# A change to a kernel

A Trainium2 kernel in raw Bass. Each change is traced through the code before it is run; then its result is given, and at the end why.

## The inputs

From the reference program:

~~~python
D_MODEL = 1024
BATCH = 1
SEQ = 256
DEPTH = 2
HEAD_DIM = 64
RET_DIM = D_MODEL // 4
RET_HEADS = RET_DIM // HEAD_DIM
RET_CHUNK = 128
SSD_DIM = D_MODEL // 2
SSD_HEADS = SSD_DIM // HEAD_DIM
SSD_GROUPS = 2
SSD_STATE = 64
SSD_CONV = 4
SSD_CHUNK = 128
SSD_CONV_DIM = SSD_DIM + 2 * SSD_GROUPS * SSD_STATE
SWA_DIM = D_MODEL // 4
SWA_HEADS = SWA_DIM // HEAD_DIM
SWA_KV_HEADS = 2
SWA_KV_DIM = SWA_KV_HEADS * HEAD_DIM
WINDOW = 128
REL_BUCKETS = 32
REL_MAX_DIST = WINDOW
MIX_DIM = RET_DIM + SSD_DIM + SWA_DIM
IN_SIZES = (RET_DIM, RET_DIM, RET_DIM, RET_DIM,
            SSD_DIM, SSD_CONV_DIM, SSD_HEADS,
            SWA_DIM, SWA_KV_DIM, SWA_KV_DIM)
IN_DIM = sum(IN_SIZES)
D_FF = 2816
N_EXPERTS = 8
TOP_K = 2
D_FF_EXPERT = 3584
N_DENSE = (DEPTH + 1) // 2
N_MOE = DEPTH // 2
DEEPNORM_ALPHA = (2 * DEPTH) ** 0.25
DEEPNORM_BETA = (8 * DEPTH) ** -0.25
LN_EPS = 1e-5
CHUNK = 64
N_MEM = 256
MLSTM_HEADS = 4
MLSTM_WIDTH = D_MODEL
QKV_BLOCK = 4
MLSTM_CONV = 4
def setup_inputs(seed=0):
    out = dict(first_inputs(seed))
    for name, value in second_inputs(seed + 1).items():
        if name != "x":
            out[name + "_2"] = value
    return out
def setup_inputs(seed=0):
    import zlib
    import numpy as np
    out = dict(_drawn_inputs(seed))
    spreads = {}
    factors = {'conv_b': 3.517,
     'ssd_norm_w': 2.783,
     'sinks': 7.304,
     'router_b': 4.965,
     'ml_conv_b_2': 3.308,
     'ml_norm_g_2': 6.043,
     'ml_skip_2': 8.0,
     'cv_ln_g_2': 4.883,
     'cv_ln_b_2': 5.718,
     'cv_b_pw_2': 3.518,
     'norm_x_2': 8.0,
     'norm_mem_2': 8.0,
     'norm_ffn_2': 2.706,
     'ffn_b_up_2': 2.691,
     'ffn_dw_b_2': 2.776,
     'final_norm_2': 2.786}
    for name, (base, spread) in spreads.items():
        noise = np.random.default_rng([zlib.crc32(name.encode()), seed]).standard_normal(out[name].shape)
        drawn = base * np.exp(spread * noise) if base else spread * noise
        out[name] = __import__('jax').numpy.asarray(drawn.astype(out[name].dtype))
    for name, factor in factors.items():
        out[name] = (out[name] * factor).astype(out[name].dtype)
    return out
~~~

## The kernel

This version passes the check below. Parts that the changes do not touch are left out, as marked.

~~~python
import math
import numpy as np
import concourse.bass as bass
from concourse import mybir
from contextlib import ExitStack
F32 = mybir.dt.float32
F32R = mybir.dt.float32r
I32 = mybir.dt.int32
ACT = mybir.ActivationFunctionType
ALU = mybir.AluOpType
AX = mybir.AxisListType.X
AP = bass.AP
D = 1024
S = 256
# ... lines 15 to 25 left out
C_ID, C_INV, C_ONE, C_TRI, C_NEG, C_SW = 0, 128, 160, 288, 416, 672
C_DEC, C_BD, C_LOW, C_IOT, C_HOT = 800, 1824, 1856, 1920, 2048
C_N = 2048 + 384
def constants():
    c = np.zeros((128, C_N), np.float64)
# ... lines 31 to 52 left out
    for b in range(32):
        c[b, C_HOT:C_HOT + 384] = ok & (bucket == b)
    c[32, C_HOT:C_HOT + 384] = np.where(ok, 0.0, NEG)
# ... lines 56 to 148 left out
class Signal:
    def __init__(self, sem, unit=1):
        self.sem, self.unit, self.n, self.total, self.at = sem, unit, 0, 0, {}
    def up(self, *step):
        self.n += self.unit
        self.total = max(self.total, self.n)
        if step:
            assert self.at.setdefault(step, self.n) == self.n, step
        return self.sem, self.unit
# ... lines 158 to 161 left out
    def all(self):
        return self.sem, max(self.total, 1)
# ... lines 164 to 174 left out
def emit_program(nc, ctx, A, out):
# ... lines 176 to 187 left out
    CST = sb("CST", [128, C_HOT])
    PC = sb("PC", [128, 12 * 128])
    AR = sb("AR", [128, ARENA])
# ... lines 191 to 196 left out
    PS = ctx.enter_context(nc.psum_tensor("PS", [128, 8, 512], F32))
    ident = CST[:, C_ID:C_ID + 128]
    ones = CST[:, C_ONE:C_ONE + 128]
# ... lines 200 to 229 left out
    relb = sm(4)
# ... lines 231 to 233 left out
    cst0, cst, hot, xin, small = sig("cst0", 16), sig("cst", 16), sig("hot", 16), sig("xin", 16), sig("small", 16)
    par0, par, par_late = sig("par0", 16), sig("par", 16), sig("par_late", 16)
# ... lines 236 to 245 left out
    pe_front, act_front, dve_front = sig("pe_front"), sig("act_front"), sig("dve_front")
# ... lines 247 to 259 left out
    PR = ar(0, 2, 128)
    PR2 = lambda i: AR[:, (128 * i if i < 8 else 15360 + 128 * i):(128 * i if i < 8 else 15360 + 128 * i) + 128]
    HOT = ar(1152, 384)
    SROW, ONER, POSF = AR[0:1, 256:336], AR[0:1, 384:512], AR[0:1, 768:1024]
    POSI = AR[0:1, 512:768].bitcast(I32)
    pc_at, row_dmas, late_dmas, at_row, late_at = {}, [], [], 0, None
    for names, r, src in rows:
        if names[0] == "norm_mix0":
            late_at = at_row
# ... lines 269 to 272 left out
        while o < r:
            tile_row = at_row + o - (late_at or 0)
            p0 = tile_row % 128
            k = min(r - o, 128 - p0)
            if late_at is None:
                row_dmas.append((tile_row // 128, PR[p0:p0 + k, tile_row // 128, :], src[o:o + k, :]))
# ... lines 279 to 282 left out
    assert 128 < late_at <= 256 and 1024 < at_row - late_at <= 1280 and at_row <= 12 * 128
    late_n = at_row - late_at
# ... lines 285 to 302 left out
    ring, slot_of, before, held = [0, 1], [], [], {}
# ... lines 304 to 334 left out
    def load(s, i):
# ... lines 336 to 342 left out
        if i == CH["mf"][0]:
            s.wait_ge(*mem_out.all())
# ... lines 345 to 481 left out
    def turn(t, parts):
        for d, s_ in parts:
            n = s_.shape[0]
            z = t.transpose(d, s_, ident[0:n, 0:n])
        return z
    XF = ar(0, 8, 256)
    def pe_to_fm(t, tag, src, banks, half=None, order=(0, 1, 2, 3), ready=None):
        for n, cp in enumerate(order):
# ... lines 490 to 496 left out
            turn(t, [(PS[:, b, 256 * ci + 128 * tt:256 * ci + 128 * tt + 128],
                      src[:, tt, 128 * (2 * cp + ci):128 * (2 * cp + ci) + 128])
                     for ci in range(2) for tt in range(2)]).then_inc(*pe_fm.up(tag, cp))
    def keep_clock(t, bank, n):
        for _ in range(n):
            t.matmul(PS[:, bank, 0:256], ident, CST[:, C_ONE:C_ONE + 256], start=True, stop=True)
    def pe_rows_to_fm(t, tag, src, half, free=None, spare=5, amid=None):
        for tt in range(2):
# ... lines 505 to 508 left out
            for cp in range(4):
# ... lines 510 to 515 left out
                z = turn(t, [(PS[:, cp, 256 * ci + 128 * tt:256 * ci + 128 * tt + 128],
# ... lines 517 to 539 left out
    def act_fm_biased(a, tag, banks, func, scale, bias, cols=XF, amid=None):
        for cp in range(4):
# ... lines 542 to 544 left out
            for ci in range(2):
                c = 2 * cp + ci
                z = a.activation(cols[:, c, :], fm_bank(banks, cp, ci), func, bias=bias(c), scale=scale(c))
# ... lines 548 to 606 left out
    ADA, ADA_OF, ADA_SUM = [], {}, ((0, 0, 16), (0, 16, 16), (0, 32, 8), (1, 0, 16), (1, 16, 16), (1, 32, 16), (0, 40, 8))
# ... lines 608 to 635 left out
    def ada_load(s, m):
        n, parts, sl, slot, prev, _ = ADA[m]
        l, q, _ = ADA_SUM[n]
# ... lines 639 to 647 left out
    def ada_step(v, m):
        n, parts, sl, slot, _, before_ = ADA[m]
        v.wait_ge(*ada_in[sl](m))
        for i, (k, c0, cols) in enumerate(parts):
            o, src = SUMMED[n][:, c0:c0 + cols], slot[:, cols * i:cols * i + cols]
            if k == 0:
                if n in SAME_SUM:
                    v.wait_ge(*pe_ada("turned", SAME_SUM[n]))
                v.wait_ge(*dve_front("c"))
                z = v.tensor_scalar(o, src, pcol("c", 0), None, ALU.mult)
            else:
                v.wait_ge(*(dve_ada.last() if i else dve_ada("step", before_)))
                z = v.scalar_tensor_tensor(o, src, pcol("c", k), o, ALU.mult, ALU.add)
            z.then_inc(*(dve_ada.up("step", m) if i + 1 == len(parts) else dve_ada.up()))
    FCOL = ar(2304, 512)
    def pe_front_step(t, m):
        _, parts, sl, slot, _, _ = ADA[m]
        t.wait_ge(*ada_in[sl](m))
        if m == 0:
            t.wait_ge(*dve_front("c"))
        for half, bank in ((0, 7), (1, 3)):
            for j in range(4):
                z = t.matmul(PS[32 * j:32 * j + 32, bank, 0:256], view(PC[:, m:m + 1], [0, 32]),
                             slot[:, 512 * j + 256 * half:512 * j + 256 * half + 256], start=(m == 0), stop=(m == 7))
        z.then_inc(*pe_ada.up("front", m))
    def pe_front_turn(t):
        t.wait_ge(*act_front("fcol"))
        t.wait_ge(*dve_front("fcol"))
        turn(t, [(PS[:, 7, 128 * n:128 * n + 128], FCOL[:, 128 * n:128 * n + 128]) for n in range(4)]).then_inc(
            *pe_ada.up("fturned"))
    def act_front_columns(a):
        a.wait_ge(*pe_ada("front", 7))
        a.activation(FCOL[:, 0:256], PS[:, 7, 0:256], ACT.Copy).then_inc(*act_front.up("fcol"))
    def dve_front_columns(v):
        v.wait_ge(*pe_ada("front", 7))
        v.tensor_copy(FCOL[:, 256:512], PS[:, 3, 0:256]).then_inc(*dve_front.up("fcol"))
    def dve_front_sum(v):
        v.wait_ge(*pe_ada("fturned"))
        v.tensor_tensor(MOD[:, 0, 0:16].rearrange("p (j n) -> p j n", j=4), view(PS[:, 7, 0:1], [32, 4], [128, 4]),
                        pcols("b_ada0", 16).rearrange("p (j n) -> p j n", j=4), ALU.add).then_inc(*dve_ada.up())
        v.wait_ge(*dve_ada.last())
        v.tensor_scalar(MOD[:, 0, 8:16], MOD[:, 0, 8:16], 1.0, None, ALU.add).then_inc(*dve_ada.up("mod", 0))
    def pe_ada_sum(t, n, bank):
        t.wait_ge(*dve_ada("step", ADA_OF[n]))
        for j in range(ADA_SUM[n][2]):
            z = t.matmul(PS[:, bank, j:j + 128], SUMMED[n][:, 128 * j:128 * j + 128], ones, start=True, stop=True)
        z.then_inc(*pe_ada.up("sum", n))
    def pe_ada_groups(t, n, bank):
        w = 32 * ADA_SUM[n][2]
        t.wait_ge(*dve_ada("step", ADA_OF[n]))
        for j in range(4):
            z = t.matmul(PS[32 * j:32 * j + 32, bank, 0:w], ones[:, 0:32], SUMMED[n][:, w * j:w * j + w], start=True,
                         stop=True)
        z.then_inc(*pe_ada.up("sum", n))
    def act_ada_groups(a, n, bank):
        w = 32 * ADA_SUM[n][2]
        a.wait_ge(*pe_ada("sum", n))
        a.activation(SUMMED[n][:, 0:w], PS[:, bank, 0:w], ACT.Copy).then_inc(*act_res.up("adacols", n))
    def pe_ada_turn(t, n, bank):
        t.wait_ge(*act_res("adacols", n))
        turn(t, [(PS[:, bank, 128 * b:128 * b + 128], SUMMED[n][:, 128 * b:128 * b + 128])
                 for b in range(ADA_SUM[n][2] // 4)]).then_inc(*pe_ada.up("turned", n))
    def dve_ada_sum(v, n, bank):
        l, q0, r = ADA_SUM[n]
        if n in (0, 2):
            v.wait_ge(*pe_ada("sum", n))
            z = v.tensor_tensor(MOD[:, l, q0:q0 + r], PS[:, bank, 0:r], pcols(f"b_ada{l}", r, q0), ALU.add)
        else:
            v.wait_ge(*pe_ada("turned", n))
            z = v.tensor_tensor(MOD[:, l, q0:q0 + r].rearrange("p (j b) -> p j b", j=4),
                                view(PS[:, bank, 0:1], [32, 4], [128, r // 4]),
                                pcols(f"b_ada{l}", r, q0).rearrange("p (j b) -> p j b", j=4), ALU.add)
        for q in (8, 16, 32, 40):
            if q0 <= q < q0 + r:
                z.then_inc(*dve_ada.up())
                v.wait_ge(*dve_ada.last())
                z = v.tensor_scalar(MOD[:, l, q:q + 8], MOD[:, l, q:q + 8], 1.0, None, ALU.add)
        z.then_inc(*dve_ada.up("mod", n))
    def sp_front(s):
        s.dma_start(CST[:, 0:C_ONE], A["cst"][:, 0:C_ONE]).then_inc(*cst0.up())
        for m in range(8):
            ada_load(s, m)
            if m == 3:
                s.dma_start(ones, A["cst"][:, C_ONE:C_ONE + 128]).then_inc(*one_in.up())
    def sp_rows(s):
        for k in range(2):
            s.dma_start(X[:, k, :], A["x"][0, 128 * k:128 * k + 128, :]).then_inc(*xin.up())
    def sp_tables(s):
        s.dma_start(CST[:, C_TRI:C_HOT], A["cst"][:, C_TRI:C_HOT]).then_inc(*cst.up())
    def pe_front_program(t):
# ... lines 738 to 769 stand in the diff
    kk = ar(2112, 2, 32)
    turns = ar(2176, 2, 32)
    RB = ar(4352, 4, 384)
    scr = nc.dram_tensor("scr_bias", [4, 128, 384], F32)
    def act_front_program(a):
# ... lines 775 to 780 stand in the diff
                       (A["ml_b_gate_2"], 16)):
            a.dma_start(SROW[:, o:o + n], AP(src.tensor, src.offset, [[n, 1], [1, n]])).then_inc(*small.up())
            o += n
# ... lines 784 to 792 stand in the diff
        a.activation(posf, PS[:, 2, 128:130], ACT.Copy)
        a.activation(view(dtb, [1, 80]), PS[:, 2, 0:80], ACT.Copy).then_inc(*act_front.up("small"))
        a.wait_ge(*act_front.last())
# ... lines 796 to 804 stand in the diff
    def act_rotary(a):
        a.wait_ge(*pool_mix("angle"))
        a.activation(SIN, ang, ACT.Sin).then_inc(*act_front.up("sin"))
        a.activation(COS, ang, ACT.Sin, scale=0.5).then_inc(*act_front.up("cos"))
    def act_bias_out(a):
        a.wait_ge(*act_front("bias", 3))
        a.dma_start(scr[:].rearrange("h p n -> p h n"), RB).then_inc(*bias_out.up())
    def act_bias_in(a):
        a.wait_ge(*bias_out.all())
        scr0 = scr[0, 0:1, 0:1]
        for h in range(4):
            a.dma_start(BT[:, h, :], AP(scr0.tensor, h * 128 * 384 + 127, [[383, 128], [1, 256]])).then_inc(*bias_in.up())
    def pool_rotary(g):
        g.wait_ge(*act_front("small"))
        g.wait_ge(*cst0.all())
        for k in range(2):
            z = g.tensor_scalar(ang[:, k, :], CST[:, C_INV:C_INV + 32], posf[:, k:k + 1], None, ALU.mult)
        z.then_inc(*pool_mix.up())
        g.wait_ge(*pool_mix.last())
        magic = 12582912.0
        g.tensor_scalar(kk, ang, 1.0 / (2 * math.pi), magic, ALU.mult, ALU.add).then_inc(*pool_mix.up())
        g.wait_ge(*pool_mix.last())
        g.tensor_scalar(kk, kk, magic, None, ALU.subtract).then_inc(*pool_mix.up())
        c1 = 6.28125
        c2 = float((np.array([2 * math.pi - c1], np.float32).view(np.uint32) & np.uint32(0xFFFFF000)).view(np.float32)[0])
        for cc in (c1, c2, 2 * math.pi - c1 - c2):
            g.wait_ge(*pool_mix.last())
            g.tensor_scalar(turns, kk, cc, None, ALU.mult).then_inc(*pool_mix.up())
            g.wait_ge(*pool_mix.last())
            g.tensor_tensor(ang, ang, turns, ALU.subtract).then_inc(*pool_mix.up())
        g.wait_ge(*pool_mix.last())
        g.tensor_scalar(ang, ang, math.pi, -math.pi, ALU.min, ALU.max).then_inc(*pool_mix.up("angle"))
    def dve_front_program(v):
        v.memset(ONER, 1.0)
        v.memset(relb[0:64, :], 1.0).then_inc(*dve_front.up("ones"))
        v.wait_ge(*pe_front("c"))
        v.tensor_copy(PC[:, 0:8], PS[:, 3, 0:8]).then_inc(*dve_front.up("c"))
        v.wait_ge(*small.all())
        v.tensor_copy(POSF, POSI).then_inc(*dve_front.up("posrow"))
        dve_front_columns(v)
        split_lo(v)
        v.wait_ge(*act_front("param", 0))
        dve_front_sum(v)
        split_lo_half(v, 0)
    def dve_cosine(v):
        v.wait_ge(*act_front("cos"))
        v.tensor_tensor(COS, COS, COS, ALU.mult).then_inc(*dve_front.up())
        v.wait_ge(*dve_front.last())
        v.tensor_scalar(COS, COS, -2.0, 1.0, ALU.mult, ALU.add).then_inc(*dve_front.up("rotary"))
    def act_late_params(a, n):
        if n == 0:
            a.wait_ge(*dve_fm(("f", 0), "lo", 3))
            a.dma_start(WR[:, :, :], A["router_w"][0].rearrange("(c p) n -> p c n", p=128)).then_inc(*misc.up())
        for dst, src in late_dmas[n::7]:
            a.dma_start(dst, src).then_inc(*par_late.up())
    def pe_late_params(t, g):
        if g == 0:
            t.wait_ge(*par_late.all())
        if g == 2:
            t.wait_ge(*act_front("late", 0))
        turn(t, [(PS[:, 2 + g % 2, 128 * (i - 4 * g):128 * (i - 4 * g) + r], PR2(i)[0:r, :])
                 for i in range(4 * g, min(4 * g + 4, 10)) for r in (min(128, late_n - 128 * i),)]).then_inc(
            *pe_front.up("late", g))
    def act_late_columns(a, parts):
        for g in parts:
            o, n = late_at + 512 * g, min(512, late_n - 512 * g)
            a.wait_ge(*pe_front("late", g))
            a.activation(PC[:, o:o + n], PS[:, 2 + g % 2, 0:n], ACT.Copy).then_inc(*act_front.up("late", g))
    def pe_rows(t, tag, cols, bank=0):
        for h in range(2):
            turn(t, [(PS[:, bank + h, 128 * c:128 * c + 128], view(cols[:, 4 * h + c:4 * h + c + 1], [0, 128]))
                     for c in range(4)]).then_inc(*pe_res.up("rows", tag, h))
    def act_rows(a, tag, dst, bank=0):
        for h in range(2):
            a.wait_ge(*pe_res("rows", tag, h))
            a.activation(dst[:, 512 * h:512 * h + 512], PS[:, bank + h, :], ACT.Copy).then_inc(*act_res.up("rows", tag, h))
    LNR = ar(2048, 2, 1024)
    GB = ar(4096, 1024)
    TT = ar(0, 2, 1024)
    LG1, LB1 = ar(8960, 1024), ar(13056, 1024)
# ... lines 885 to 951 left out
    def pe_mixer1(t, l):
        if l == 0:
            t.wait_ge(*xin.all())
            t.wait_ge(*act_front("bias", 3))
# ... lines 956 to 962 left out
        def turn_x(c):
            if c > 1:
                t.wait_ge(*act_mix("xs", l, c - 2))
            turn(t, [(PS[:, 4 + c % 2, 128 * tt:128 * tt + 128], XC1[:, c, 128 * tt:128 * tt + 128])
                     for tt in range(2)]).then_inc(*pe_mix.up("xs", l, c))
        def turn_qk(cp):
            t.wait_ge(*dve_mix("lg", l, 2 * cp))
            turn(t, [(PS[:, 6 + cp, 256 * ci + 128 * tt:256 * ci + 128 * tt + 128],
# ... lines 971 to 994 left out
        def decay(h):
# ... lines 996 to 999 left out
            t.matmul(PS[:, b, 128:256], col(0), ones, start=True, stop=False)
            t.matmul(PS[:, b, 128:256], col(1), tri, start=False, stop=True).then_inc(*pe_mix.up("e8", l, h))
        def turn_probs(h):
# ... lines 1003 to 1009 left out
            turn(t, [(PS[:, b, 128 * i:128 * i + 128], LG[:, h, 128 * i:128 * i + 128]) for i in range(3)]).then_inc(
# ... lines 1011 to 1031 left out
        def turn_dt():
            t.wait_ge(*act_ev(f"in{l}dt", 0))
            turn(t, [(PS[:, 3, 8 * k:8 * k + 8], FDT[0:8, 128 * k:128 * k + 128]) for k in range(2)]).then_inc(
# ... lines 1035 to 1048 left out
        t.wait_ge(*cst.all())
        t.matmul(PS[:, 3, 0:8], tri, AA[:, 0:8], start=True, stop=True)
        t.matmul(PS[:, 3, 8:16], ones, AA[:, 0:8], start=True, stop=False)
# ... lines 1052 to 1062 left out
        turn(t, [(PS[:, 2, 128 * k:128 * k + 128], FV[:, 128 * k:128 * k + 128]) for k in range(2)]).then_inc(
# ... lines 1064 to 1112 left out
        def turn_mix(cp):
            t.wait_ge(*dve_mix(("swa", "retout", "ssd", "ssd")[cp], l))
            turn(t, [(PS[:, MIX_BANKS[cp], 256 * ci + 128 * tt:256 * ci + 128 * tt + 128],
# ... lines 1116 to 1167 left out
    def act_mixer1(a, l):
# ... lines 1169 to 1180 left out
        def ev_xs(c):
            a.wait_ge(*pe_mix("xs", l, c))
            if l and c == 0:
                a.wait_ge(*mem_out.all())
# ... lines 1185 to 1254 left out
        for h in range(4):
            a.activation(LG[:, h, 0:128], LG[:, h, 0:128], ACT.Exp, bias=ng[:, h:h + 1], accum_out=den[:, h:h + 1])
            z = a.activation(LG[:, h, 128:384], LG[:, h, 128:384], ACT.Exp, bias=ng[:, 4 + h:5 + h],
# ... lines 1258 to 1295 left out
    def dve_mixer1(v, l):
# ... lines 1297 to 1343 left out
        def rotate():
# ... lines 1345 to 1348 left out
            v.wait_ge(*dve_front("rotary"))
            v.wait_ge(*act_front("sin"))
# ... lines 1351 to 1374 left out
        v.wait_ge(*act_front("alog"))
# ... lines 1376 to 1388 left out
        v.wait_ge(*bias_in.all())
# ... lines 1390 to 1575 left out
    def pe_memory(t):
        t.wait_ge(*dve_two("normed", 1, "mem"))
        t.wait_ge(*act_res("rows", (0, 1), 1))
        for cp in range(4):
            if cp > 1:
                t.wait_ge(*act_front("late", (1, 2)[cp - 2]))
            turn(t, [(PS[:, MEM_BANKS[cp], 256 * ci + 128 * tt:256 * ci + 128 * tt + 128],
# ... lines 1583 to 1753 left out
    def pe_router(t):
# ... lines 1755 to 1759 left out
        def turn_rows(tt):
            for cp in range(4):
# ... lines 1762 to 1765 left out
                turn(t, [(PS[:, cp, 256 * ci + 128 * tt:256 * ci + 128 * tt + 128],
# ... lines 1767 to 1781 left out
        t.wait_ge(*misc.all())
# ... lines 1783 to 1788 left out
        t.matmul(PS[:, 1, 8:16], ones, RK[:, 0, :], start=True, stop=False)
        t.matmul(PS[:, 1, 8:16], tri, RK[:, 1, :], start=False, stop=True)
        t.matmul(PS[:, 1, 16:24], ones, RK[:, 0, :], start=True, stop=False)
        t.matmul(PS[:, 1, 16:24], ones, RK[:, 1, :], start=False, stop=True).then_inc(*pe_moe.up("ranked"))
        pe_key_part(t, i, cols, 5, 1, range(4, 8)).then_inc(*used.up(i))
    def act_router(a):
        a.wait_ge(*dve_res("combined", 1, 0))
        for tt in range(2):
            for cp in range(2 * tt, 4):
                a.wait_ge(*pe_moe("xf", tt, cp))
                for ci in range(2):
                    c = 2 * cp + ci
                    z = a.activation(XFR[:, c, 128 * tt:128 * tt + 128], PS[:, cp, 256 * ci + 128 * tt:256 * ci + 128 * tt + 128],
                                     ACT.Identity, bias=HSH[:, c:c + 1], scale=HSC[:, c:c + 1])
# ... lines 1803 to 1901 left out
    def pool_slots(g):
        g.wait_ge(*slots_clear.all())
# ... lines 1904 to 1925 left out
    def pe_turn_slots(t, x, half):
        t.wait_ge(*(dve_moe("gather", x, 0) if half else dve_moe("gather", x - 1, 1)))
        t.wait_ge(*slots_in[half](x))
        turn(t, [(PS[:, 7, 128 * c:128 * c + 128], SLOTS[0][:, 128 * c:128 * c + 128] if half == 0 else
# ... lines 1930 to 1948 left out
    def act_scaled_bias(a):
        a.wait_ge(*bias_row.all())
        a.activation(LB1, LB1, ACT.Copy, scale=ALPHA).then_inc(*act_moe.up("bias"))
# ... lines 1952 to 1955 left out
    def dve_scaled_bias(v, k):
        v.wait_ge(*act_moe("bias"))
# ... lines 1958 to 1993 left out
    def pe_turn(t, x):
        t.wait_ge(*dve_moe("gather", 7, 1))
        turn(t, [(PS[:, 7, 128 * k:128 * k + 128], PP[:, x % 2, k, :]) for k in range(2)]).then_inc(*pe_moe.up("turn", x))
    def act_turn(a, x):
        a.wait_ge(*pe_moe("turn", x))
        a.activation(PPT[:, :], PS[:, 7, 0:256], ACT.Copy).then_inc(*act_moe.up("turn", x))
    def scatter_bank(x, q):
        return q if x == 7 else 7
    def pe_scatter(t, x, q):
        k, ns = q // 2, slice(512 * (q % 2), 512 * (q % 2) + 512)
        if q == 0 or (x, q) == (7, 1):
            t.wait_ge(*dve_moe("ylo", x, q if x == 7 else 1))
            t.wait_ge(*act_moe("turn", x))
# ... lines 2007 to 2079 left out
    def pe_turn_hidden(t, n):
# ... lines 2081 to 2083 left out
        turn(t, [(PS[:, 4, 128 * j:128 * j + 128], HFm[:, n % 2, 128 * j:128 * j + 128]) for j in range(4)]).then_inc(
# ... lines 2085 to 2230 left out
    def sp_rest(s):
        s.wait_ge(*dve_moe("y", 7, 1))
        i = 0
        for x in range(NEXP):
            for b_ in range(7):
                for nm in ("expert_w_gate", "expert_w_up"):
                    for _, src in u_blk(A[nm][0, x], 512 * b_, 512 * b_ + 512, ""):
# ... lines 2238 to 2241 left out
                for _, src in u_tm(A["expert_w_down"][0, x], 4 * b_, 4 * b_ + 4, ""):
# ... lines 2243 to 2246 left out
    def pe_rest_body(t):
        t.wait_ge(*dve_moe("y", 7, 1))
        i = 0
        for x in range(NEXP):
# ... lines 2251 to 2258 left out
            turn(t, [(PS[:, 2, 128 * k:128 * k + 128], G1[:, k, :]) for k in range(2)]).then_inc(*pe_rest.up("turn", x))
            t.wait_ge(*act_rest("turn", x))
            for b_ in range(7):
# ... lines 2262 to 2272 left out
                turn(t, [(PS[:, 3, 128 * j:128 * j + 128], H1[:, 128 * j:128 * j + 128]) for j in range(4)]).then_inc(
# ... lines 2274 to 2292 left out
    def act_rest_body(a):
        a.wait_ge(*dve_moe("y", 7, 1))
        for x in range(NEXP):
# ... lines 2296 to 2299 left out
            a.wait_ge(*pe_rest("turn", x))
            a.activation(GT1, PS[:, 2, 0:256], ACT.Copy).then_inc(*act_rest.up("turn", x))
# ... lines 2302 to 2377 left out
    def dve_fold(v, m):
        l, j = m // 4, m % 4
        if m == 0:
            v.wait_ge(*small_in.all())
# ... lines 2382 to 2421 left out
    def pe_layer2(t, l):
# ... lines 2423 to 2463 left out
        def turn_gates():
            t.wait_ge(*act_two("gatecols", l))
            turn(t, [(PS[:, 7, 128 * k:128 * k + 128], GCOL[:, 128 * k:128 * k + 128]) for k in range(2)]).then_inc(
# ... lines 2467 to 2519 left out
        t.matmul(PS[:, 2, 8:16], ones, SPF[:, 0:8], start=True, stop=False)
        t.matmul(PS[:, 2, 8:16], tri, SPF[:, 8:16], start=False, stop=True).then_inc(*pe_two.up("cumsum", l))
        def gate_rows():
            t.wait_ge(*dve_two("g", l))
            turn(t, [(PS[0:4, 3, 128 * k:128 * k + 128], Gc[:, 4 * k:4 * k + 4]) for k in range(2)]).then_inc(
                *pe_two.up("grow", l))
        def highest(hs):
            for h in hs:
                if h == 2:
                    t.wait_ge(*dve_two("norm", l))
                t.matmul(PS[:, 3 - h // 2, 256 * (h % 2):256 * (h % 2) + 256], view(ident[0:4, h:h + 1], [0, 128]), MR,
# ... lines 2531 to 2533 left out
        turn(t, [(PS[:, 2, 16 + 4 * k:20 + 4 * k], MR[:, 128 * k:128 * k + 128]) for k in range(2)]).then_inc(
# ... lines 2535 to 2537 left out
        def values():
            t.wait_ge(*dve_two("weights", 3, l))
            for h in range(4):
                t.matmul(PS[:, 2, h:h + 128], EE[:, h, 0:128], ones, start=True, stop=True)
            for h in range(4):
                t.matmul(PS[:, 2, 4 + h:132 + h], EE[:, h, 128:256], ones, start=True, stop=False)
                z = t.matmul(PS[:, 2, 4 + h:132 + h], EE[:, h, 256:384], ones, start=False, stop=True)
# ... lines 2545 to 2582 left out
        for cp in range(4):
            t.wait_ge(*dve_two("tap", 2 * cp, 30, l))
            t.wait_ge(*dve_two("tap", 2 * cp + 1, 30, l))
            turn(t, [(PS[:, FOUR[cp], 256 * tt + 128 * ci:256 * tt + 128 * ci + 128],
# ... lines 2587 to 2614 left out
        for h in range(4):
# ... lines 2616 to 2623 left out
            turn(t, [(PS[:, b, 256 * n_ + 128 * k:256 * n_ + 128 * k + 128],
# ... lines 2625 to 2652 left out
    def act_layer2(a, l):
        places = fm_places(l)
        def ev_bias(key, j, dst, func, name, off, pad=0):
            a.wait_ge(*used(CH[key][j]))
            for ci in range(2):
                c = 2 * j + ci
                z = a.activation(dst(c) if callable(dst) else dst[:, c, pad:pad + 256],
                                 PS[:, places[key, j][0], 256 * ci:256 * ci + 256], func, bias=pcol(name, off + c))
# ... lines 2661 to 2681 left out
        def first_taps(j):
            a.wait_ge(*dve_two("glu", j, l))
            for c in (2 * j, 2 * j + 1):
                z = a.activation(UC[:, c, :], UP[:, c, 0:256], ACT.Identity, bias=pcol(f"cv_dw_b{l}", c),
# ... lines 2686 to 2700 left out
        def ev_m(j):
            ev_bias(f"in2{l}m", j, XM, ACT.Identity, f"b_in{l}", 0, 3)
            a.wait_ge(*act_ev(f"in2{l}m", j))
            for c in (2 * j, 2 * j + 1):
                z = a.activation(XC[:, c, :], XM[:, c, 0:256], ACT.Identity, bias=pcol(f"ml_conv_b{l}", c),
# ... lines 2706 to 2761 left out
        for j in range(2):
            ev_bias(f"in2{l}s", j, GS, ACT.Sigmoid, f"b_in{l}", 32)
            split_hi(a)
            if j == 0:
                a.wait_ge(*dve_two("heads", l))
                for i in range(8):
                    k, h = i // 4, i % 4
                    z = a.activation(HT[:, k, 256 * h:256 * h + 256], PS[:, SB[h], 256 * k:256 * k + 256], ACT.Identity,
                                     bias=HB8[:, i:i + 1], scale=HS8[:, i:i + 1])
# ... lines 2771 to 2804 left out
        for _ in range(3):
# ... lines 2806 to 2813 left out
        for h in range(4):
            a.wait_ge(*dve_two("xmax", h, l))
            for k in range(2):
                z = a.activation(P4[:, h, 256 * k:256 * k + 256], PS[:, 4 + h, 256 * k:256 * k + 256], ACT.Exp,
                                 bias=ngx[:, 2 * h + k:2 * h + k + 1], scale=0.0625,
# ... lines 2819 to 2829 left out
        for _ in range(3):
# ... lines 2831 to 2841 left out
        for p in range(N_PAIRS):
            for q, nm in ((0, "g"), (1, "u")):
# ... lines 2844 to 2846 left out
                for ci in range(2):
                    z = a.activation(PD[:, p % 2, 2 * q + ci, 2:258], PS[:, (p % 2) * 2 + q, 256 * ci:256 * ci + 256],
                                     ACT.Identity, bias=pcol(f"ffn_b_up{l}", 22 * q + 2 * p + ci))
# ... lines 2850 to 2860 left out
    def dve_layer2(v, l):
# ... lines 2862 to 2889 left out
        v.wait_ge(*small_in.all())
# ... lines 2891 to 3065 left out
        for _ in range(3):
# ... lines 3067 to 3071 left out
        for _ in range(4):
# ... lines 3073 to 3100 left out
        for _ in range(2):
# ... lines 3102 to 3161 left out
    def dve_final(v):
        for k in range(2):
            for nb in range(2):
# ... lines 3165 to 3168 left out
                v.wait_ge(*fin_in.all())
# ... lines 3170 to 3288 left out
    def sync_program2(s):
# ... lines 3290 to 3297 left out
        s.wait_ge(*stored.all())
# ... lines 3299 to 3345 left out
_INS = ["x", "c", "positions", "rel_bias", "w_ada", "b_ada", "w_in", "w_out", "conv_w", "conv_b", "dt_bias", "a_log",
# ... lines 3347 to 3352 left out
def kernel(**inputs):
# ... lines 3354 to 3356 left out
    arrays, A = {}, {}
    for name in _INS:
        a = np.ascontiguousarray(inputs[name])
        arrays[f"in_{name}_dram"] = a
        A[name] = nc.dram_tensor(f"in_{name}_dram", a.shape, mybir.dt.from_np(a.dtype), kind="ExternalInput").ap()
    a = constants()
    arrays["in_cst_dram"] = a
    A["cst"] = nc.dram_tensor("in_cst_dram", a.shape, mybir.dt.float32, kind="ExternalInput").ap()
# ... lines 3365 to 3368 left out
~~~

## The check

Each version is built for the chip and then run in the instruction-level simulator with its race detector on. The run must end, and the outputs must be finite and agree with the reference within bounds. A version can fail by a data race, a semaphore race, a deadlock, NaN or inf, wrong values, a read of memory that it has not written, or a refusal by the build. The simulator fills memory that was never written with NaN and refuses most reads of bytes that still belong to an earlier tile.

## Change 1, to the kernel above

~~~diff
--- before.py
+++ after.py
@@ -738,32 +738,29 @@
         t.wait_ge(*cst0.all())
         t.wait_ge(*c_in.all())
         turn(t, [(PS[:, 3, 0:8], PR[0:8, 0, :])]).then_inc(*pe_front.up("c"))
-        pe_front_step(t, 0)
-        t.wait_ge(*par0.all())
-        turn(t, [(PS[:, 0, 0:128], PR[:, 0, :])]).then_inc(*pe_front.up("param", 0))
-        pe_front_step(t, 1)
-        pe_front_step(t, 2)
-        pe_front_step(t, 3)
-        t.wait_ge(*dve_front("posrow"))
-        t.matmul(PS[:, 2, 0:80], ONER, SROW, start=True, stop=True)
-        for k in range(2):
-            z = t.matmul(PS[:, 2, 128 + k:129 + k], POSF[:, 128 * k:128 * k + 128], ONER[:, 0:1], start=True, stop=True)
-        z.then_inc(*pe_front.up("small"))
-        t.wait_ge(*par.all())
-        turn(t, [(PS[:, 1, 0:late_at - 128], PR[0:late_at - 128, 1, :])]).then_inc(*pe_front.up("param", 1))
-        pe_front_step(t, 4)
         t.wait_ge(*hot.all())
         for h in range(4):
             if h == 3:
                 t.wait_ge(*act_front("bias", 0))
             t.matmul(PS[:, 4 + h % 3, 0:384], view(relb[0:33, h:h + 1], [0, 128]), HOT[0:33, :], start=True,
                      stop=True).then_inc(*pe_front.up("bias", h))
-            if h == 1:
-                pe_front_step(t, 5)
-        pe_front_step(t, 6)
-        for _ in range(6):
-            t.matmul(PS[:, 2, 0:128], ident, ident, start=True, stop=True)
-        pe_front_step(t, 7)
+        pe_front_step(t, 0)
+        t.wait_ge(*par0.all())
+        turn(t, [(PS[:, 0, 0:128], PR[:, 0, :])]).then_inc(*pe_front.up("param", 0))
+        pe_front_step(t, 1)
+        pe_front_step(t, 2)
+        t.wait_ge(*dve_front("posrow"))
+        t.matmul(PS[:, 2, 0:80], ONER, SROW, start=True, stop=True)
+        for k in range(2):
+            z = t.matmul(PS[:, 2, 128 + k:129 + k], POSF[:, 128 * k:128 * k + 128], ONER[:, 0:1], start=True, stop=True)
+        z.then_inc(*pe_front.up("small"))
+        pe_front_step(t, 3)
+        t.wait_ge(*par.all())
+        turn(t, [(PS[:, 1, 0:late_at - 128], PR[0:late_at - 128, 1, :])]).then_inc(*pe_front.up("param", 1))
+        for m in range(4, 8):
+            pe_front_step(t, m)
+            for _ in range(4 if m < 7 else 0):
+                t.matmul(PS[:, 5, 0:128], ident, ident, start=True, stop=True)
         pe_front_turn(t)
         t.wait_ge(*one_in.all())
     ang = ar(2048, 2, 32)
@@ -775,6 +772,9 @@
         for n, (tile, dst, src) in enumerate(row_dmas):
             if tile == 0:
                 a.dma_start(dst, src).then_inc(*(par0 if n else c_in).up())
+        a.wait_ge(*dve_front("ones"))
+        a.dma_start(relb[0:32, :], A["rel_bias"]).then_inc(*hot.up())
+        a.dma_start(HOT[0:33, :], A["cst"][0:33, C_HOT:C_N]).then_inc(*hot.up())
         a.dma_start(POSI, A["positions"]).then_inc(*small.up())
         o = 0
         for src, n in ((A["dt_bias"], 16), (A["a_log"], 16), (A["d_skip"], 16), (A["sinks"], 8), (A["router_b"], 8),
@@ -784,9 +784,9 @@
         for tile, dst, src in row_dmas:
             if tile:
                 a.dma_start(dst, src).then_inc(*par.up())
-        a.wait_ge(*dve_front("ones"))
-        a.dma_start(relb[0:32, :], A["rel_bias"]).then_inc(*hot.up())
-        a.dma_start(HOT[0:33, :], A["cst"][0:33, C_HOT:C_N]).then_inc(*hot.up())
+        for h in range(4):
+            a.wait_ge(*pe_front("bias", h))
+            a.activation(RB[:, h, :], PS[:, 4 + h % 3, 0:384], ACT.Copy).then_inc(*act_front.up("bias", h))
         a.wait_ge(*pe_front("param", 0))
         a.activation(PC[:, 8:128], PS[:, 0, 8:128], ACT.Copy).then_inc(*act_front.up("param", 0))
         a.wait_ge(*pe_front("small"))
@@ -796,9 +796,6 @@
         a.activation(alog, alog, ACT.Exp).then_inc(*act_front.up("alog"))
         a.wait_ge(*pe_front("param", 1))
         a.activation(PC[:, 128:late_at], PS[:, 1, 0:late_at - 128], ACT.Copy).then_inc(*act_front.up("param", 1))
-        for h in range(4):
-            a.wait_ge(*pe_front("bias", h))
-            a.activation(RB[:, h, :], PS[:, 4 + h % 3, 0:384], ACT.Copy).then_inc(*act_front.up("bias", h))
         act_front_columns(a)
         split_hi(a)
         split_hi_half(a, 0)
~~~

### Trace

1. Hunks in order.
 - PE front: the four bias matmuls (banks 4, 5, 6, 4, behind `hot.all()`) move ahead of `pe_front_step(t, 0)`. "small" moves ahead of step 3. Six fillers into `PS[:, 2, 0:128]` go, and four fillers into `PS[:, 5, 0:128]` follow each of steps 4, 5 and 6.
 - ACT, first hunk: the `ones` wait and the two `hot` DMAs move ahead of the `small` DMAs.
 - ACT, second hunk: the bias copies into `RB` move to just after the `par` DMAs.
 - ACT, third hunk: the old bias loop goes.

2. Can the new order deadlock? ACT issues `c_in`/`par0`, then waits `dve_front("ones")`, which DVE raises after two memsets with no wait before them. Then come `hot`, `small`, `par`, then the wait on `pe_front("bias", 0)`. PE needs `cst0`, `c_in` and `hot` for bias 0, all issued earlier. At h = 3 it needs `act_front("bias", 0)`, which ACT supplies after PE bias 0. Later, `dve_front("posrow")` needs `small.all()`, issued before the ACT loop. The chain runs forward.

3. Do counts match? New `pe_front` order is c=1, bias 0..3=2..5, param 0=6, small=7, param 1=8. ACT waits for 2, 3, 4, 5, 6, 7, 8 in that order. `act_front` starts with bias 0..3=1..4, then param 0=5. Each increment comes from one in-order engine stream, and names are resolved through `at`. `hot.all()` covers both DMAs.

4. Operands of the moved matmuls: `relb[0:64, :]` is memset, then rows 0:32 are overwritten by a DMA after `dve_front("ones")`, so row 32 stays 1.0. `HOT[0:33]` is words 1152..1535, apart from PR (0..255), SROW, ONER, POSI and POSF (ending at 1023). K=33 and N=384 fit one bank. RB is words 4352..5887; the ADA slot placement is left out, so an overlap with earlier RB writes cannot be decided.

5. Bank 4 is written by h = 0 and h = 3. The second write waits `act_front("bias", 0)`, whose increment rides on the copy that reads bank 4. That pair is ordered.

6. Bank 3: "c" at 0:8 is read by DVE, and step 0 waits `dve_front("c")` before writing bank 3. Bank 2: "small" is written once, then read by ACT; the removed fillers no longer touch it. Bank 1: param 1, read by ACT. Removed ordering: `pe_mixer1` waits `act_front("bias", 3)`, which no longer follows the param 1 and small reads. However `pe_front_turn` waits `act_front("fcol")`, and `act_front_columns` comes after both reads in ACT order, its wait closing banks 1 and 2.

7. Bank 5: bias h = 1 goes to 4 + 1 = 5. ACT reads `PS[:, 4 + h % 3, 0:384]`, columns 0:384 of bank 5, after `pe_front("bias", 1)`. The first filler after step 4 writes columns 0:128 there. What makes PE wait for that read, signalled as `act_front("bias", 1)` = 2? Going through PE's waits from bias 1 to the filler:
 - `act_front("bias", 0)` = 1, satisfied before the ACT copy for h = 1.
 - `ada_in[sl](m)`, m = 0..4, DMA completions issued by SP; some lines of `ada_load` are left out, but no printed line ties them to ACT's bias copies.
 - `dve_front("c")`, raised from PE's "c".
 - `par0.all()`, DMAs issued before the loop.
 - `dve_front("posrow")`, behind `small.all()`, also issued before the loop.
 - `par.all()`, issued by ACT immediately before the bias loop.
 None of these follows the ACT copy of bank 5.

8. Does a later wait help? `act_front("fcol")` sits in `pe_front_turn`, after all twelve fillers, so it is too late. In the old code the fillers used bank 2, and the wait for bias 0 at h = 3 came after ACT's two bank-2 copies, so it covered them. The new bank has no such cover. Several steps probably separate the accesses in time, but that is no order. The Trainium skill asks that PSUM be semaphore-guarded by bank and quadrant, since a TensorE write beside a ScalarE read of one bank is a collision.

9. Bank 6 has one write and one read in this stretch, and the fillers do not touch it. No filler result is read, so their values do not matter.

10. Weighing: waits, counts and operands of the moved code hold. The unordered pair is PE's filler write to bank 5 against ACT's h = 1 bias read, present on every run as a missing edge. The forecast is a data race report. A hidden edge through the SP loads is the main doubt.

Verdict before the run: it fails with a data race (chance of passing: 17 in 100).

### Result

The version failed with a data race.

~~~text
PsumBankConflict: PSUM bank conflict (core 0): PE WRITE(PS) and the earlier Activation READ(PS) both use PSUM bank 5, partitions 0-31, and nothing orders them: the earlier instruction is Activation instruction #19 and engine PE is only synchronized with Activation instructions through #18.
Prior Instruction I-1018 : ACT Activation wait:S[pe_front]>=3 out=[dt.float32@AR_set+4736:[[16680, 128], [1, 384]]] in=[dt.float32@PS_set+2560:[[4096, 128], [1, 384]], 0, 1, 0] func=ActivationFunctionType.Copy  update:S[act_front]++1
Current Instruction I-5515 :  PE Matmult out=[dt.float32@PS_set+2560:[[4096, 128], [1, 128]]] in=[dt.float32@CST_set:[[2048, 128], [1, 128]], dt.float32@CST_set:[[2048, 128], [1, 128]]] start_tensor_calc=True stop_tensor_calc=True tile_size=(128, 128) tile_position=(0, 0) 
~~~

## Trying a fix

Step 7 found this pair: I-1018, waiting `pe_front` >= 3, is the h = 1 copy into `RB` (AR 4352 + 384 = 4736). It reads PS+2560, bank 5, where I-5515 writes 128 filler columns. PE has seen only ACT's #18, the h = 0 copy; it needs `act_front("bias", 1)` before the fillers.

~~~diff
--- before.py
+++ after.py
@@ -758,4 +758,5 @@
         t.wait_ge(*par.all())
         turn(t, [(PS[:, 1, 0:late_at - 128], PR[0:late_at - 128, 1, :])]).then_inc(*pe_front.up("param", 1))
+        t.wait_ge(*act_front("bias", 1))
         for m in range(4, 8):
             pe_front_step(t, m)
~~~

The wait for `act_front` >= 2 puts all twelve fillers after the only read of bank 5 in this stretch. ACT reaches that copy needing only `pe_front` >= 3, raised earlier on PE, so no cycle forms, and no count changes. Bank 5's next printed writer comes later on PE. The remaining risk is a second fault hidden by the first, likeliest in the earlier write of `RB` against left-out `ADA` slots. Chance of passing: 86 in 100.

The patched version passed the check.

The run confirms that the added wait orders bank 5, and it bears out no fault in the `RB` placement, where the try guessed at left-out lines; the patched version was not run on a chip. The patch cures the fault and keeps the whole change. It also holds back `pe_front_step(t, 4)`, which writes only banks 7 and 3, so the wait could stand after that step, before the first filler. ACT also waits earlier for `dve_front("ones")` and `pe_front("bias", 0)`, but both are met before `pe_front` reaches 3: bias 1 on PE follows bias 0 and `hot.all()`, and ACT issues the `hot` DMAs after the `ones` wait. So they add no cycle.

## Why change 1 failed

The deciding rule is the message's: two engines use one PSUM bank and nothing orders them. The Trainium skill's PSUM page says that the chip does not arbitrate: a TensorE write that overlaps a ScalarE read in one bank and quadrant raises `PSUM_COLLISION` and can corrupt the read. Before the change, the fillers' own bank 2 was covered by the h = 3 wait, which followed ACT's copies out of it.

The trace in hindsight. The forecast of a data race was right. Step 7 decided it by listing PE's waits from the h = 1 matmul to the first filler and comparing their values with the one needed. Steps 3 and 8 hold as well.

Step 7 rested partly on left-out lines of `ada_load`; the message settles that doubt, since no hidden edge ordered the pair. Step 4 left a possible overlap of `RB` with ADA slots undecided; the patched version keeps that placement and passes the check.

To carry over. When dummy matmuls move to another PSUM bank, or the reads of a bank are reordered around them, find each other engine's last earlier access to the new bank and check that PE is ordered after it. A wait for that access's semaphore value, for a later value raised by a compute instruction of the same engine, or a chain through another engine that starts from such a value will do; a wait for an earlier copy does not cover it.
